# A change to a kernel

A Trainium2 kernel in raw Bass. Each change is traced through the code before it is run; then its result is given, and at the end why.

## The inputs

From the reference program:

~~~python
D_MODEL = 1024
BATCH = 1
SEQ = 1024
DEPTH = 1
D_MIX = D_MODEL
N_BRANCH = 3
LRU_HEADS = 4
LRU_BLOCK = D_MIX // LRU_HEADS
LRU_CONV_WIDTH = 4
LRU_C = 8.0
HGRN_HEADS = 8
HGRN_DK = D_MIX // HGRN_HEADS
HGRN_DV = D_MIX // HGRN_HEADS
HGRN_CHUNK = 64
GATE_CLIP = 30.0
CONF_WIDTH = 31
MEM_LEN = 256
XA_HEADS = 4
XA_HEAD_DIM = D_MODEL // XA_HEADS
D_FF = 4 * D_MODEL
EPS = 1e-6
IN_SPLIT_SIZES = (D_MIX, D_MIX,
                  D_MIX, D_MIX, D_MIX, D_MIX,
                  D_MIX, D_MIX,
                  N_BRANCH * D_MODEL)
N_IN = sum(IN_SPLIT_SIZES)
kernel_name = "hybrid_rglru_hgrn2_conformer_block"
~~~

The reference program's inputs, by name, type and shape:

~~~text
x: float32 [1, 1024, 1024]
mem: float32 [1, 256, 1024]
hgrn_lower_bounds: float32 [1, 1024]
norm_pre_mix: float32 [1, 1024]
norm_post_mix: float32 [1, 1024]
w_in: float32 [1, 1024, 11264]
lru_conv_w: float32 [1, 4, 1024]
lru_conv_b: float32 [1, 1024]
lru_wx: float32 [1, 4, 256, 256]
lru_bx: float32 [1, 1024]
lru_wa: float32 [1, 4, 256, 256]
lru_ba: float32 [1, 1024]
lru_lambda: float32 [1, 1024]
hgrn_norm_g: float32 [1, 128]
conf_dw_w: float32 [1, 31, 1024]
conf_dw_b: float32 [1, 1024]
conf_ln_g: float32 [1, 1024]
conf_ln_b: float32 [1, 1024]
w_branch: float32 [1, 3, 1024, 1024]
w_mix_out: float32 [1, 1024, 1024]
norm_pre_xa: float32 [1, 1024]
norm_post_xa: float32 [1, 1024]
mem_norm_g: float32 [1, 1024]
xa_wq: float32 [1, 1024, 1024]
xa_wkv: float32 [1, 1024, 2048]
xa_wo: float32 [1, 1024, 1024]
norm_pre_mlp: float32 [1, 1024]
norm_post_mlp: float32 [1, 1024]
mlp_w1: float32 [1, 1024, 4096]
mlp_w2: float32 [1, 4096, 1024]
~~~

## The kernel

This version passes the check below. Parts that the changes do not touch are left out, as marked.

~~~python
from contextlib import ExitStack
import concourse.bass as bass
from concourse import mybir
F32 = mybir.dt.float32
F32R = mybir.dt.float32r
U8 = mybir.dt.uint8
ACT = mybir.ActivationFunctionType
ALU = mybir.AluOpType
AX_X = mybir.AxisListType.X
P = 128
D = 1024
T = 1024
M = 256
KB = D // P
HALF = T // 2
CHUNK = 128
NCH = T // CHUNK
LEVELS = 7
CW, LW = 31, 4
# ... lines 20 to 29 left out
 LRU_BA, LRU_LAM, HG_G, CONF_B, CONF_G, CONF_LB) = range(16)
LRU_W = 16
# ... lines 32 to 36 left out
N_CONF = N_KV + 2 * KB
N_LRU = N_CONF + 2 * KB
N_HG = N_LRU + 2 * KB
N_GATE = N_HG + 4 * KB
N_BR = N_GATE + 3 * KB
N_MIX = N_BR + 2 * 3 * KB
N_Q = N_MIX + 2 * KB
N_WO = N_Q + 2 * KB
N_MLP = N_WO + 2 * KB
N_END = N_MLP + 2 * 2 * FFB * KB
W_BR = N_BR
W_MIX = W_BR + 3 * KB
W_Q = W_MIX + KB
# ... lines 50 to 55 stand in the diff
        self.eng, self.sem, self.base, self.k = eng, sem, 0, 0
    def at(self, ins):
        ins.then_inc(self.sem, 1)
        self.k += 1
        return self.base + self.k
    def wait(self, value):
        self.eng.wait_ge(self.sem, value)
    def loop(self, per, start=0):
        self.per, self.start, self.before = per, start, self.base + self.k
    def body(self, i):
        self.base, self.k = self.before + (i - self.start) * self.per, 0
    def end(self, n):
        assert self.k == self.per, (self.k, self.per)
        self.base, self.k = self.before + (n - self.start) * self.per, 0
def runs(eng, n, peel=1):
    yield from range(peel)
    with eng.Fori(peel, n) as i:
        yield i
def first(i):
    return type(i) is int and i == 0
def build(nc, xT, memT, wall, lru_gates, params, masks, ident_in, out):
    with ExitStack() as ctx:
        def sem(name):
            return ctx.enter_context(nc.semaphore(name))
        def sems(name, n=2):
            return [sem(f"{name}{i}") for i in range(n)]
        origin = -(-nc.sbuf_base // 64) * 64
        def at(name, offset, shape, dt=F32):
            return nc.alloc_sbuf_tensor_at(name, shape, dt, offset=origin + offset)
        ROW = T * 4
        HROW = HALF * 4
        ident = at("ident", 0, [P, P])
        ones = at("ones", 512, [P, P])
# ... lines 89 to 92 left out
        WGT = 1472 + 4 * KB * NP + 512 + 64
# ... lines 94 to 97 left out
        KV_SLOT = (0, 2, 1, 3)
        M0 = N_CONF // 2
        HT = WGT + 6 * ROW
# ... lines 101 to 103 left out
        CONV = HT + 16 * ROW
        PAD = CW - 1
        UB = (T + PAD + 2) * 4
        ub = [at(f"ub{p}", CONV + p * UB, [P, T + PAD]) for p in range(2)]
        sigb = at("sigb", CONV + 2 * UB, [P, T])
        cacc = [at(f"cacc{p}", CONV + 2 * UB + (1 + p) * ROW, [P, T]) for p in range(2)]
        cout = at("cout", CONV + 2 * UB + 3 * ROW, [P, T])
        gbuf = at("gbuf", CONV + 2 * UB + 4 * ROW, [P, T])
        cmu = at("cmu", CONV + 2 * UB + 5 * ROW, [P, T])
        crs = at("crs", CONV + 2 * UB + 6 * ROW, [P, T])
        ARENA = CONV + 2 * UB + 7 * ROW
# ... lines 115 to 121 stand in the diff
        mask_f = at("mask_f", ARENA + 19 * ROW, [P, LEVELS, CHUNK // 2])
        x_sb = at("x_sb", ARENA, [P, KB, T])
        mem = at("mem", ARENA + 8 * ROW, [P, KB, M])
        mem_g = at("mem_g", ARENA + 10 * ROW, [P, KB, M])
# ... lines 126 to 152 left out
                 "kr", "krt", "qpf", "state", "osq")
        hg = {}
        for i, name in enumerate(names):
# ... lines 156 to 168 stand in the diff
        rn = [at(f"rn{h}", ARENA + 19 * ROW + h * HROW, [P, HALF]) for h in range(2)]
        assert origin + ARENA + 20 * ROW <= nc.sbuf_usable_end, (origin + ARENA + 20 * ROW, nc.sbuf_usable_end)
        hx_hi = [at(f"hx_hi{h}", HT + h * 8 * ROW, [P, KB, HALF], F32R) for h in range(2)]
        hx_lo = [at(f"hx_lo{h}", HT + h * 8 * ROW + 4 * ROW, [P, KB, HALF], F32R) for h in range(2)]
        kh, kl = (at(f"k_{s}", HT + 2 * i * ROW, [P, KB, M], F32R) for i, s in enumerate(("hi", "lo")))
        vh, vl = (at(f"v_{s}", HT + (4 + 2 * i) * ROW, [P, MT, D], F32R) for i, s in enumerate(("hi", "lo")))
        prob = [at(f"prob{i}", HT + (8 + i) * ROW, [P, ST, M]) for i in range(2)]
        pt_hi = at("pt_hi", HT + 10 * ROW, [P, MT, HALF], F32R)
        pt_lo = at("pt_lo", HT + 11 * ROW, [P, MT, HALF], F32R)
        ps = [ctx.enter_context(nc.psum_tensor(f"ps{u}", [P, T], F32)) for u in range(2)]
# ... lines 179 to 184 stand in the diff
        glu_d = dram("glu_d", [KB // 2, P, T])
        conv_d = dram("conv_d", [KB, P, T])
        lru_d = dram("lru_d", [KB, P, T])
        hgrn_d = dram("hgrn_d", [KB, P, T])
        gate_d = dram("gate_d", [3 * KB, P, T])
        x_d = dram("x_d", [D, T])
        branch_d = (lru_d, hgrn_d, conv_d)
        def half_pair(d, t, h):
            return d[bass.ds(t, 2), :, h * HALF:(h + 1) * HALF].rearrange("t p n -> p t n")
        def rows_pair(d, j, h):
            return d[2 * j * P:(2 * j + 2) * P, h * HALF:(h + 1) * HALF].rearrange("(t p) n -> p t n", p=P)
        def pc(c, j):
            return par[:, bass.ds(c, 1), j]
        eps = small[:, 15:16]
        def one(d, t):
            return d[bass.ds(t, 1)].rearrange("t p n -> p (t n)")
# ... lines 201 to 205 left out
        w_split = sem("w_split")
        w_high = sem("w_high")
        mm_done = sem("mm_done")
        evac = sems("evac")
        dve_step, act_step = sem("dve_step"), sem("act_step")
        exps_ready = sem("exps_ready")
        consts_ready = sem("consts_ready")
        mem_sq_done, mem_acc_done, mem_stat, mem_rt = sem("mem_sq_done"), sem("mem_acc_done"), sem("mem_stat"), sem("mem_rt")
        mem_scaled, mem_normed = sem("mem_scaled"), sem("mem_normed")
# ... lines 215 to 221 stand in the diff
        ylru_stored = sem("ylru_stored")
        hsig, hsigq, hsigg, diag_done, lv_ready, lv_done, lv_free = (
            sem(s) for s in ("hsig", "hsigq", "hsigg", "diag_done", "lv_ready", "lv_done", "lv_free"))
        vtr_done, vtok_done, kr_ready, ktr_done, krt_done, ds_done, state_ready = (
            sem(s) for s in ("vtr_done", "vtok_done", "kr_ready", "ktr_done", "krt_done", "ds_done", "state_ready"))
# ... lines 227 to 237 stand in the diff
        hn_ready, hn_hi_done, hx_split = sem("hn_ready"), sem("hn_hi_done"), sem("hx_split")
        q_hi_done, kv_loaded = sem("q_hi_done"), sem("kv_loaded")
        sc_done, nmax_ready, exp_done, p_ready, tr_done, pt_hi_done, pt_split, pv_done, o_hi_done, o_split = (
            sem(s) for s in ("sc_done", "nmax_ready", "exp_done", "p_ready", "tr_done", "pt_hi_done", "pt_split",
                             "pv_done", "o_hi_done", "o_split"))
        relu_done, ff_hi_done, ff_split, ysq_done = (sem(s) for s in ("relu_done", "ff_hi_done", "ff_split", "ysq_done"))
        out_stored = sem("out_stored")
        block = ctx.enter_context(nc.Block())
        @block.tensor
        def _(pe):
# ... lines 248 to 251 left out
            def take(m, u):
                pe.wait_ge(w_split, 2 * (m - M0) + u + 1)
                pe.wait_ge(evac[u], m)
            def product(u, out, hi, lo, cols=slice(None)):
                for k in range(KB):
                    mm = mm3(out, w_hi[:, u, k], w_lo[:, u, k], hi[:, k, cols], lo[:, k, cols], k == 0, k == KB - 1)
                return mm
            def half_of(u, n):
                cols = slice(n * HALF, (n + 1) * HALF)
                return product(u, ps[u][:, cols], h_hi, h_lo, cols)
            def full_tile(m, u):
# ... lines 263 to 273 stand in the diff
                if n >= 2:
                    pe.wait_ge(evac[u], n // 2)
                for k in range(KB):
                    mm = nc.tensor.matmul(ps[u][:, 0:M], w_kv[:, slot, k], mem_g[:, k], start=k == 0, stop=k == KB - 1)
                mm.then_inc(mm_done, 1)
            def values_tile(n):
                slot, group, pair = KV_SLOT[n % 4], (n - KB) // 4, n % 4
# ... lines 281 to 349 left out
                def product(c, ch):
                    mm = nc.tensor.matmul(xb[:, ch], hg["vtok"][:, ch], hg["attn"][:, ch], start=True, stop=c == 0)
                    if c:
                        before = slice((c - 1) * CHUNK, c * CHUNK)
                        mm = nc.tensor.matmul(xb[:, ch], hg["state"][:, before], hg["qpf"][:, ch], start=False, stop=True)
                    return mm
# ... lines 356 to 406 left out
            def all_tokens_sum(acc, ready, count, done):
                pe.wait_ge(ready, count)
                for n in range(2):
                    cols = slice(n * HALF, (n + 1) * HALF)
                    mm = nc.tensor.matmul(xa[:, cols], ones[:], acc[:, cols], start=True, stop=True)
                mm.then_inc(done, 1)
# ... lines 413 to 434 stand in the diff
            with_norm(N_MIX + KB, hx_hi[1], hx_lo[1], 0, 1)
            pe.wait_ge(hx_split, 4)
            with_norm(N_Q, hx_hi[0], hx_lo[0], 1, 1)
# ... lines 438 to 458 left out
            def values(h, hd):
                i = h * XA_HEADS + hd
# ... lines 461 to 466 stand in the diff
                        w = slice(t * P, (t + 1) * P)
                        mm = mm3(spare[dt], vh[:, mt, w], vl[:, mt, w], pt_hi[:, mt], pt_lo[:, mt], mt == 0, mt == MT - 1)
                    mm.then_inc(pv_done, 1)
            pe.wait_ge(kv_loaded, 64)
            for h in range(2):
# ... lines 472 to 474 left out
                for hd in range(XA_HEADS):
                    if hd + 1 < XA_HEADS:
                        scores(h, hd + 1)
# ... lines 478 to 485 stand in the diff
                pe.wait_ge(hx_split, 8 + 4 * (h + 1))
                for kind, b in MLP_ORDER:
                    if kind == "up":
# ... lines 489 to 497 stand in the diff
                        pe.wait_ge(ff_split, KB * (FFB * h + b + 1))
                        with_norm(n0, hx_hi[b % 2], hx_lo[b % 2])
                    n0 += KB
            norm_stat(1, 5)
        @block.vector
        def _(dve):
            v = nc.vector
            s = Steps(dve, dve_step)
            def done(ins):
                s.wait(s.at(ins))
            def low(out, full, hi):
                return v.tensor_tensor(out, full, hi.bitcast(F32), ALU.subtract)
            def scaled(out, x, gain, r):
                return v.scalar_tensor_tensor(out, x, gain, r, ALU.mult, ALU.mult)
            def newton(y, t, total, scale):
                done(v.scalar_tensor_tensor(t, total, EPS / scale, t, ALU.add, ALU.mult))
                return v.scalar_tensor_tensor(y, t, 1.5, y, ALU.subtract, ALU.mult)
            def add(out, a, b):
                return v.tensor_tensor(out, a, b, ALU.add)
            def mul(out, a, b):
                return v.tensor_tensor(out, a, b, ALU.mult)
            def sub(out, a, b):
                return v.tensor_tensor(out, a, b, ALU.subtract)
# ... lines 521 to 602 left out
            def conv_taps(src, c, taps, base):
                for j in taps:
                    w = pc(c, CONF_W + j)
                    acc = cacc[j % 2][:]
                    if j >= 2:
                        s.wait(base + j - 1)
                        ins = v.scalar_tensor_tensor(acc, src[:, j:j + T], w, acc, ALU.mult, ALU.add)
                    elif j == 0:
                        ins = affine(acc, src[:, 0:T], w, pc(c, CONF_B))
                    else:
                        ins = v.tensor_scalar(acc, src[:, j:j + T], w, None, ALU.mult)
                    s.at(ins)
                return base + CW
# ... lines 616 to 778 left out
            with dve.Fori(1, KB) as h:
                s.body(h)
                head(h)
            s.end(KB)
# ... lines 783 to 871 stand in the diff
                if j == 0:
                    ins = add(nacc[h][:], nt[:, 0], nt[:, 1])
                else:
                    done(add(nacc[h][:], nacc[h][:], nt[:, 0]))
                    ins = add(nacc[h][:], nacc[h][:], nt[:, 1])
                if j < 3:
                    ins.then_inc(xn_used, 1)
# ... lines 879 to 881 left out
            def residual(c, pairs):
                h, gain = c % 2, (G_POST_MIX, G_POST_XA, G_POST_MLP)[c // 2]
                for j in pairs:
                    for u in range(2):
                        t = 2 * j + u
                        last = s.at(scaled(xx[h][:, t], xx[h][:, t], par[:, t, gain:gain + 1], rn[h][:]))
# ... lines 888 to 910 left out
            def beside(c, q, pair):
                h = c % 2
                pair(0)
                recip(h, q)
                residual(c, (0, 1))
                pair(1)
                residual(c, (2, 3))
                pair(2)
                if c < 4:
                    recip(h, q + 1)
                    renorm(c, (0, 1))
                pair(3)
                if c < 4:
                    renorm(c, (2, 3))
            def queries_out(h, j):
# ... lines 926 to 932 stand in the diff
            beside(1, 1, lambda j: queries_out(0, j))
            for j in range(4):
# ... lines 935 to 953 left out
            for h in range(2):
                softmax(h * XA_HEADS)
                for hd in range(XA_HEADS):
# ... lines 957 to 960 left out
                    low(pt_lo[:], xa[:].rearrange("p (m n) -> p m n", m=MT), pt_hi[:]).then_inc(pt_split, 1)
                    for dt in range(2):
                        t = 2 * hd + dt
                        dve.wait_ge(o_hi_done, 2 * i + dt + 1)
                        low(yb_lo[h][:, t], spare[dt], yb_hi[h][:, t]).then_inc(o_split, 1)
            dve.wait_ge(x_stored, 16 * 8)
# ... lines 967 to 977 stand in the diff
                    dve.wait_ge(ff_hi_done, n + 1)
                    low(hx_lo[b % 2][:, t], sqm[:, u], hx_hi[b % 2][:, t]).then_inc(ff_split, 1)
# ... lines 980 to 1007 stand in the diff
                            else:
                                done(add(nacc[h][:], nacc[h][:], sqm[:, 0]))
                                ins = add(nacc[h][:], nacc[h][:], sqm[:, 1])
# ... lines 1011 to 1017 left out
        def _(act):
            a = nc.scalar
            s = Steps(act, act_step)
            def done(ins):
                s.wait(s.at(ins))
            def copy(out, x, scale=1.0):
                return a.activation(out, x, ACT.Copy, scale=scale)
            def rsqrt(y, t, x, scale):
                done(a.activation(y, x, ACT.Abs_reciprocal_sqrt, bias=eps, scale=scale))
                return a.activation(t, y, ACT.Square, scale=(scale / 2) ** 0.5)
# ... lines 1028 to 1126 left out
            act.wait_ge(glu_stored, 16 * KB // 2)
            act.wait_ge(conv_stored, 16 * KB // 2)
            head(0)
            s.loop(1, start=1)
            with act.Fori(1, KB) as h:
                s.body(h)
# ... lines 1133 to 1151 stand in the diff
                        if r or not first(i):
                            act.wait_ge(gate_stored[u], 48 * i + 16 * r)
                        act.wait_ge(mm_done, 2 * m + u + 1)
# ... lines 1155 to 1194 stand in the diff
                h = c % 2
                act.wait_ge(x_new, 4 * c + j + 1)
# ... lines 1197 to 1206 left out
            def normed_high(c, j):
                hi = (hx_hi, yb_hi)[c // 2][c % 2]
# ... lines 1209 to 1236 left out
                    normed_high(c, 3)
            def queries_high(h, j):
# ... lines 1239 to 1245 stand in the diff
            beside(1, 1, lambda j: queries_high(0, j))
            for j in range(4):
# ... lines 1248 to 1259 left out
            for h in range(2):
                exponentials(h * XA_HEADS)
                for hd in range(XA_HEADS):
# ... lines 1263 to 1268 left out
                    copy(pt_hi[:], xa[:].rearrange("p (m n) -> p m n", m=MT)).then_inc(pt_hi_done, 1)
                    for dt in range(2):
                        act.wait_ge(pv_done, 2 * i + dt + 1)
                        copy(yb_hi[h][:, 2 * hd + dt], spare[dt]).then_inc(o_hi_done, 1)
# ... lines 1273 to 1289 stand in the diff
            for h in range(2):
# ... lines 1291 to 1306 stand in the diff
                                act.wait_ge(evac[u], m0 + j + 1)
                            a.activation(sqm[:], xx[h][:, 2 * j:2 * j + 2], ACT.Square).then_inc(ysq_done, 1)
                    m0 += KB // 2
# ... lines 1310 to 1324 left out
        def _(sp):
            def weights(m, u, shift=0):
                if type(m) is not int or m > M0:
                    sp.wait_ge(w_split, 2 * (m - M0) + u - 1)
                sp.dma_start(w_raw[:, u], wall[bass.ds(2 * m + u - shift, 1)].rearrange("o p n -> p (o n)")).then_inc(w_loaded[u], 16)
# ... lines 1330 to 1381 left out
            def hgrn_store(h):
                sp.wait_ge(hy_ready, h)
                sp.dma_start(one(hgrn_d, h - 1), hg["gg"][:]).then_inc(hy_stored, 16)
                sp.wait_ge(hy_stored, 16 * h)
            sp.sem_inc(hy_free, 1)
            for h in runs(sp, KB):
# ... lines 1388 to 1392 left out
                else:
                    hgrn_store(h)
                    sp.sem_inc(hy_free, 1)
            def gate_store(m):
# ... lines 1397 to 1446 stand in the diff
                weight_tiles(n, n + KB, shift)
            sp.wait_ge(mm_done, N_Q + KB)
            for q, buf in enumerate((kh, kl, vh, vl)):
                sp.dma_start(buf[:].bitcast(F32).rearrange("p a b -> p (a b)"), kv_d[q]).then_inc(kv_loaded, 16)
# ... lines 1451 to 1467 left out
    lx, ly, hq, hf, hi, hgate, ca, cg = (win[i] for i in range(8))
# ... lines 1469 to 1509 left out
~~~

## The check

Each version is built for the chip and then run in the instruction-level simulator with its race detector on. The run must end, and the outputs must be finite and agree with the reference within bounds. A version can fail by a data race, a semaphore race, a deadlock, NaN or inf, wrong values, a read of memory that it has not written, or a refusal by the build. The simulator fills memory that was never written with NaN and refuses most reads of bytes that still belong to an earlier tile.

## Change 1, to the kernel above

~~~diff
--- before.py
+++ after.py
@@ -50,6 +50,12 @@
 W_WO = W_Q + KB
 W_MLP = W_WO + KB
 W_END = W_MLP + 2 * FFB * KB
+BR_SPLITS = {q: (q + 4,) for q in range(20)}
+BR_SPLITS.update({4: (), 5: (8, 9), 6: (10,), 7: (11,)})
+def stage_loads(p):
+    return p // 2 + 1 if p < 8 else p // 2 - 1
+def sums_to(q):
+    return 2 * sum((i // 4) % 3 > 0 for i in range(q + 1))
 MLP_ORDER = [("up", 0), ("up", 1), ("down", 0), ("up", 2), ("down", 1), ("up", 3), ("down", 2), ("down", 3)]
 class Steps:
     def __init__(self, eng, sem):
@@ -115,7 +121,8 @@
         kv_sb = [at(f"kv{i}", CONV + 2 * i * ROW, s, F32R) for i, s in
                  enumerate(([P, KB, M], [P, KB, M], [P, MT, D], [P, MT, D]))]
         macc = at("macc", CONV, [P, KB, HALF])
-        gst = at("gst", CONV + 4 * ROW, [P, 2, HALF])
+        gst = [at(f"gst{i}", (CONV + 4 * ROW, ARENA + 18 * ROW)[i], [P, 2, HALF]) for i in range(2)]
+        cdev = at("cdev", HT + 8 * ROW, [P, KB, T])
         assert 5 * ROW <= 2 * UB + 3 * ROW
         xx = [at(f"xx{h}", CONV + h * 4 * ROW, [P, KB, HALF]) for h in range(2)]
         sqm = at("sqm", ARENA - ROW, [P, 2, HALF])
@@ -156,13 +163,13 @@
             hg[name] = at(f"hg_{name}", ARENA + i * ROW, [P, T])
         hqp = [at(f"hg_qp{i}", ARENA + 7 * ROW + i * HROW, [P, HALF]) for i in range(2)]
         hg["qs"] = at("hg_qs", CONV, [P, T])
-        hg["nw"] = at("hg_nw", CONV + ROW, [P, T])
-        assert 2 * ROW <= 2 * UB
+        hg["nw"] = at("hg_nw", CONV + 2 * UB + 6 * ROW, [P, T])
+        assert ROW <= UB
         hg["oc"] = at("hg_oc", CONV + 2 * UB + ROW, [P, T])
         hg["rt"] = at("hg_rt", CONV + 2 * UB + 2 * ROW, [P, T])
         yb_hi = [at(f"yb_hi{s}", ARENA + s * 8 * ROW, [P, KB, HALF], F32R) for s in range(2)]
         yb_lo = [at(f"yb_lo{s}", ARENA + s * 8 * ROW + 4 * ROW, [P, KB, HALF], F32R) for s in range(2)]
-        yst = at("yst", ARENA + 16 * ROW, [P, 2, HALF])
+        yst = [at(f"yst{i}", ARENA + (16 + i) * ROW, [P, 2, HALF]) for i in range(2)]
         xs = at("xs", ARENA + 16 * ROW, [P, 2, HALF])
         nt = at("nt", ARENA + 17 * ROW, [P, 2, HALF])
         nacc = [at(f"nacc{h}", ARENA + 18 * ROW + h * HROW, [P, HALF]) for h in range(2)]
@@ -179,6 +186,9 @@
         xa = ctx.enter_context(nc.psum_tensor("xa", [P, T], F32))
         xb = ctx.enter_context(nc.psum_tensor("xb", [P, T], F32))
         spare = [ps[u][:, HALF:] for u in range(2)]
+        stat = [xa[:, h * HALF:(h + 1) * HALF] for h in range(2)]
+        def half_bank(u, r):
+            return ps[u][:, r * HALF:(r + 1) * HALF]
         def dram(name, shape, dt=F32):
             return nc.dram_tensor(name, shape, dt, kind="Internal").ap()
         kv_d = [dram(f"kv_d{i}", [P, 2 * T]) for i in range(4)]
@@ -215,7 +225,7 @@
         kv_hi_done, kv_stored = sem("kv_hi_done"), sem("kv_stored")
         xsq_done, xacc_done, x_stat, x_rt = sem("xsq_done"), sem("xacc_done"), sem("x_stat"), sem("x_rt")
         h_normed, h_hi_done, h_split = sem("h_normed"), sem("h_hi_done"), sem("h_split")
-        conv_done, conv_stored, glu_stored, glu_loaded = sem("conv_done"), sem("conv_stored"), sem("glu_stored"), sem("glu_loaded")
+        conv_done, conv_stored, glu_stored, glu_loaded = sem("conv_done"), sem("conv_stored"), sem("glu_stored"), sems("glu_loaded")
         lg_loaded, lg_split, xc_ready, xc_hi_done, lru_split = (sem(s) for s in ("lg_loaded", "lg_split", "xc_ready", "xc_hi_done", "lru_split"))
         lmm_done, lgate_done, la_ready, ldec_done, lm_ready, lmult_done, ylru_ready = (
             sem(s) for s in ("lmm_done", "lgate_done", "la_ready", "ldec_done", "lm_ready", "lmult_done", "ylru_ready"))
@@ -227,11 +237,13 @@
         out_done, osq_done, oc_done, hstat_done, hrt_done, hy_ready, hy_stored, hy_free = (
             sem(s) for s in ("out_done", "osq_done", "oc_done", "hstat_done", "hrt_done", "hy_ready", "hy_stored", "hy_free"))
         gate_stored = sems("gate_stored")
-        csum_ready, cmean_mm, cmean_ready, cdev_loaded, cdev_ready, cdev_sq, cvar_ready, cvar_mm, cstd_ready = (
-            sem(s) for s in ("csum_ready", "cmean_mm", "cmean_ready", "cdev_loaded", "cdev_ready", "cdev_sq",
+        csum_ready, cmean_mm, cmean_ready, cdev_ready, cdev_sq, cvar_ready, cvar_mm, cstd_ready = (
+            sem(s) for s in ("csum_ready", "cmean_mm", "cmean_ready", "cdev_ready", "cdev_sq",
                              "cvar_ready", "cvar_mm", "cstd_ready"))
-        y_loaded, y_pre, y_hi_done, y_split = (sem(s) for s in ("y_loaded", "y_pre", "y_hi_done", "y_split"))
-        g_loaded, g_used, mg_ready, mg_hi_done, mg_split = (sem(s) for s in ("g_loaded", "g_used", "mg_ready", "mg_hi_done", "mg_split"))
+        cdev_loaded, y_loaded = sems("cdev_loaded", KB // 2), sems("y_loaded")
+        y_pre, y_hi_done, y_split = (sem(s) for s in ("y_pre", "y_hi_done", "y_split"))
+        g_loaded = sems("g_loaded")
+        g_used, mg_hi_done, mg_split = (sem(s) for s in ("g_used", "mg_hi_done", "mg_split"))
         sq_done = sem("sq_done")
         nacc_ready, nstat_done, nrt_done = sems("nacc_ready"), sems("nstat_done"), sems("nrt_done")
         xs_loaded, x_new, xnsq_done, xn_used, x_stored = (sem(s) for s in ("xs_loaded", "x_new", "xnsq_done", "xn_used", "x_stored"))
@@ -263,11 +275,15 @@
                 take(m, u)
                 half_of(u, 0)
                 half_of(u, 1).then_inc(mm_done, 1)
-            def half_tiles(m0, m1, hi, lo):
-                with pe.Fori(m0, m1) as m:
-                    for u in range(2):
-                        take(m, u)
-                        product(u, ps[u][:, 0:HALF], hi, lo).then_inc(mm_done, 1)
+            def half_pair(m, r, hi, lo):
+                for u in range(2):
+                    pe.wait_ge(w_split, 2 * m + u + 1)
+                    pe.wait_ge(evac[u], max(m - 1, N_BR // 2) if type(m) is int else m - 1)
+                    product(u, half_bank(u, r), hi, lo).then_inc(mm_done, 1)
+            def half_tiles(m0, hi, lo):
+                with pe.Fori(m0 // 2, m0 // 2 + 2) as i:
+                    for r in range(2):
+                        half_pair(2 * i + r, r, hi, lo)
             def keys_tile(n):
                 slot, u = KV_SLOT[n % 4], n % 2
                 pe.wait_ge(kvw_loaded[slot], 16 * (n // 4 + 1))
@@ -413,22 +429,27 @@
             all_tokens_sum(cmu, csum_ready, KB, cmean_mm)
             for i in range(6):
                 pe.wait_ge(y_split, 4 * (i + 1))
-                half_tiles((N_BR + KB * i) // 2, (N_BR + KB * (i + 1)) // 2, yb_hi[i % 2], yb_lo[i % 2])
-                if i == 0:
-                    all_tokens_sum(crs, cvar_ready, KB, cvar_mm)
+                if i > 1:
+                    half_tiles((N_BR + KB * i) // 2, yb_hi[i % 2], yb_lo[i % 2])
+                    continue
+                for j in range(4):
+                    half_pair(N_BR // 2 + 4 * i + j, j % 2, yb_hi[i], yb_lo[i])
+                    if i and j == 0:
+                        all_tokens_sum(crs, cvar_ready, KB, cvar_mm)
             def norm_stat(h, q):
                 pe.wait_ge(nacc_ready[h], q)
-                nc.tensor.matmul(spare[h], ones[:], nacc[h][:], start=True, stop=True).then_inc(nstat_done[h], 1)
+                nc.tensor.matmul(stat[h], ones[:], nacc[h][:], start=True, stop=True).then_inc(nstat_done[h], 1)
             def with_norm(n0, hi, lo, h=None, q=None):
                 m = n0 // 2
                 if h is None:
-                    half_tiles(m, m + 4, hi, lo)
+                    half_tiles(m, hi, lo)
                     return
-                half_tiles(m, m + 1, hi, lo)
+                half_pair(m, 0, hi, lo)
                 norm_stat(h, q)
-                half_tiles(m + 1, m + 3, hi, lo)
+                half_pair(m + 1, 1, hi, lo)
+                half_pair(m + 2, 0, hi, lo)
                 norm_stat(h, q + 1)
-                half_tiles(m + 3, m + 4, hi, lo)
+                half_pair(m + 3, 1, hi, lo)
             pe.wait_ge(mg_split, 8)
             with_norm(N_MIX, hx_hi[0], hx_lo[0])
             pe.wait_ge(mg_split, 16)
@@ -461,6 +482,9 @@
                 pe.wait_ge(pt_split, i + 1)
                 if i:
                     pe.wait_ge(o_split, 2 * i)
+                else:
+                    for u in range(2):
+                        pe.wait_ge(evac[u], N_WO // 2)
                 for dt in range(2):
                     t = 2 * hd + dt
                     for mt in range(MT):
@@ -478,8 +502,10 @@
                     probs_turn(h, hd)
                     values(h, hd)
             pe.wait_ge(o_split, 8)
-            with_norm(N_WO, yb_hi[0], yb_lo[0])
+            half_pair(N_WO // 2, 0, yb_hi[0], yb_lo[0])
             pe.wait_ge(o_split, 16)
+            for j in range(1, 4):
+                half_pair(N_WO // 2 + j, j % 2, yb_hi[0], yb_lo[0])
             with_norm(N_WO + KB, yb_hi[1], yb_lo[1], 0, 3)
             for h in range(2):
                 n0 = N_MLP + h * 2 * FFB * KB
@@ -489,9 +515,10 @@
                         if b == 0 and h == 0:
                             with_norm(n0, yb_hi[h], yb_lo[h], 1, 3)
                         elif b == 0:
-                            half_tiles(n0 // 2, n0 // 2 + 1, yb_hi[h], yb_lo[h])
+                            half_pair(n0 // 2, 0, yb_hi[h], yb_lo[h])
                             norm_stat(0, 5)
-                            half_tiles(n0 // 2 + 1, n0 // 2 + 4, yb_hi[h], yb_lo[h])
+                            for j in range(1, 4):
+                                half_pair(n0 // 2 + j, j % 2, yb_hi[h], yb_lo[h])
                         else:
                             with_norm(n0, yb_hi[h], yb_lo[h])
                     else:
@@ -783,89 +810,87 @@
             scores_out(KB - 1, LEVELS)
             states(KB)
             normed_output(KB, gated_output(KB, N_GATE // 2))
-            def split_branch(idx, j):
-                q = 4 * idx + j
-                dve.wait_ge(y_loaded, 16 * q + 16)
-                t = bass.ds(2 * j, 2)
-                if idx % 3 == 2:
-                    cols = slice((idx // 3) * HALF, (idx // 3 + 1) * HALF)
-                    for u in range(2):
-                        done(sub(yst[:, u], cmu[:, cols], yst[:, u]))
-                        mul(yst[:, u], yst[:, u], crs[:, cols]).then_inc(y_pre, 1)
-                dve.wait_ge(y_hi_done, q + 1)
-                low(yb_lo[idx % 2][:, t], yst[:], yb_hi[idx % 2][:, t]).then_inc(y_split, 1)
+            def centred(p):
+                idx, j = divmod(p, 4)
+                cols = slice((idx // 3) * HALF, (idx // 3 + 1) * HALF)
+                dve.wait_ge(cdev_ready, KB)
+                for u in range(2):
+                    mul(yst[p % 2][:, u], cdev[:, 2 * j + u, cols], crs[:, cols]).then_inc(y_pre, 1)
+            def split_branch(p):
+                idx, j = divmod(p, 4)
+                dve.wait_ge(y_hi_done, p + 1)
+                low(yb_lo[idx % 2][:, 2 * j:2 * j + 2], yst[p % 2][:], yb_hi[idx % 2][:, 2 * j:2 * j + 2]).then_inc(y_split, 1)
             v.memset(ub[0][:, 0:PAD], 0.0)
             done(v.memset(crs[:], 0.0))
-            s.loop(CW)
-            with dve.Fori(0, KB // 2) as i:
-                s.body(i)
-                dve.wait_ge(glu_loaded, 16 * i + 16)
-                last = conv_taps(ub[0], 2 * i + 1, range(CW), s.base)
+            for i in range(KB // 2):
+                dve.wait_ge(glu_loaded[i % 2], 16 * (i // 2) + 16)
+                last = conv_taps(ub[1 - i % 2], 2 * i + 1, range(CW), s.base + s.k)
                 conv_end(i + KB // 2, True, last)
-                split_branch(0, i)
-            s.end(KB // 2)
-            dve.wait_ge(cmean_ready, 1)
-            for idx in range(6):
-                h, br = idx // 3, idx % 3
-                s.loop(2 if idx in (1, 4) else 0)
-                with dve.Fori(0, KB // 2) as j:
-                    s.body(j)
-                    if idx < 5:
-                        split_branch(idx + 1, j)
-                    if idx == 0:
-                        for u, buf in enumerate((cout, gbuf)):
-                            dve.wait_ge(cdev_loaded, 32 * j + 32)
-                            sub(buf[:], buf[:], cmu[:]).then_inc(cdev_ready, 1)
-                        for u, buf in enumerate((cout, gbuf)):
-                            dve.wait_ge(cdev_sq, 2 * j + u + 1)
-                            if u:
-                                dve.wait_ge(cvar_ready, 2 * j + 1)
-                            add(crs[:], crs[:], buf[:]).then_inc(cvar_ready, 1)
-                        dve.wait_ge(cvar_ready, 2 * j + 2)
-                    m = N_BR // 2 + 4 * idx + j
-                    q = 4 * idx + j
-                    dve.wait_ge(g_loaded, 16 * q + 16)
+                split_branch(i)
+            def mixed_low(q):
+                h, j = q // 12, q % 4
+                for u in range(2):
+                    t = 2 * j + u
+                    dve.wait_ge(mg_hi_done, KB * h + t + 1)
+                    low(hx_lo[h][:, t], macc[:, t], hx_hi[h][:, t]).then_inc(mg_split, 1)
+            for q in range(24):
+                idx, j = divmod(q, 4)
+                m = N_BR // 2 + q
+                slot = gst[q % 2]
+                for p in BR_SPLITS.get(q, ()):
+                    if (p // 4) % 3 == 2:
+                        centred(p)
+                    split_branch(p)
+                if idx == 0:
+                    if j == 0:
+                        dve.wait_ge(cmean_ready, 1)
+                    dve.wait_ge(cdev_loaded[j], 16)
                     for u in range(2):
-                        dve.wait_ge(mm_done, 2 * m + u + 1)
-                        mul(gst[:, u], ps[u][:, 0:HALF], gst[:, u]).then_inc(evac[u], 1)
-                    if idx:
-                        dve.wait_ge(g_used, 8 * idx)
+                        t = 2 * j + u
+                        sub(cdev[:, t], cmu[:], cdev[:, t]).then_inc(cdev_ready, 1)
+                dve.wait_ge(g_loaded[q % 2], 16 * (q // 2) + 16)
+                for u in range(2):
+                    dve.wait_ge(mm_done, 2 * m + u + 1)
+                    out_ = slot[:, u] if idx % 3 else macc[:, 2 * j + u]
+                    mul(out_, half_bank(u, q % 2), slot[:, u]).then_inc(evac[u], 1)
+                if idx % 3:
+                    if idx % 3 == 2:
+                        dve.wait_ge(g_used, sums_to(q - 4))
                     for u in range(2):
                         dve.wait_ge(evac[u], m + 1)
-                        t = bass.ds(2 * j + u, 1)
-                        if br == 0:
-                            ins = v.tensor_copy(macc[:, t], gst[:, u])
-                        else:
-                            ins = add(macc[:, t], macc[:, t], gst[:, u])
-                        ins.then_inc(g_used, 1)
-                    if br == 2:
-                        for u in range(2):
-                            t = bass.ds(2 * j + u, 1)
-                            dve.wait_ge(mg_hi_done, KB * h + 2 * j + u + 1)
-                            low(hx_lo[h][:, t], macc[:, t], hx_hi[h][:, t]).then_inc(mg_split, 1)
-                s.end(KB // 2)
+                        t = 2 * j + u
+                        add(macc[:, t], macc[:, t], slot[:, u]).then_inc(g_used, 1)
                 if idx == 0:
+                    for u, buf in enumerate((cout, gbuf)):
+                        dve.wait_ge(cdev_sq, 2 * j + u + 1)
+                        if j or u:
+                            dve.wait_ge(cvar_ready, 2 * j + u)
+                        add(crs[:], crs[:], buf[:]).then_inc(cvar_ready, 1)
+                if ((q - 1) // 4) % 3 == 2 and q:
+                    mixed_low(q - 1)
+                if q == 4:
                     dve.wait_ge(cstd_ready, 1)
                     done(newton(crs[:], cout[:], xa[:], 1.0 / D))
+            mixed_low(23)
             def sum_out(turn, h, j):
                 n = KB * turn + 2 * j
                 for u in range(2):
                     t = 2 * j + u
                     dve.wait_ge(sq_done, n + u + 1)
                     if t == KB - 1:
-                        v.tensor_copy(xx[h][:, t], ps[u][:, 0:HALF]).then_inc(evac[u], 1)
+                        v.tensor_copy(xx[h][:, t], half_bank(u, j % 2)).then_inc(evac[u], 1)
                     if t == 0:
                         ins = v.tensor_copy(nacc[h][:], sqm[:, u])
                     else:
                         ins = add(nacc[h][:], nacc[h][:], sqm[:, u])
                     if t < KB - 1:
                         done(ins)
-                        v.tensor_copy(xx[h][:, t], ps[u][:, 0:HALF]).then_inc(evac[u], 1)
+                        v.tensor_copy(xx[h][:, t], half_bank(u, j % 2)).then_inc(evac[u], 1)
                     else:
                         ins.then_inc(nacc_ready[h], 1)
             def recip(h, q):
                 dve.wait_ge(nrt_done[h], q)
-                done(newton(rn[h][:], nacc[h][:], spare[h], 1.0 / D))
+                done(newton(rn[h][:], nacc[h][:], stat[h], 1.0 / D))
             def new_squares(c, j):
                 h = c % 2
                 dve.wait_ge(xnsq_done, 4 * c + j + 1)
@@ -926,7 +951,7 @@
                 for u in range(2):
                     t = 2 * j + u
                     dve.wait_ge(q_hi_done, KB * h + t + 1)
-                    low(yb_lo[h][:, t], ps[u][:, 0:HALF], yb_hi[h][:, t]).then_inc(evac[u], 1)
+                    low(yb_lo[h][:, t], half_bank(u, j % 2), yb_hi[h][:, t]).then_inc(evac[u], 1)
             for j in range(4):
                 sum_out(0, 0, j)
             beside(0, 1, lambda j: sum_out(1, 1, j))
@@ -967,11 +992,11 @@
             for j in range(4):
                 sum_out(2, 0, j)
             beside(2, 3, lambda j: sum_out(3, 1, j))
-            def up_out(m, h, b, j):
+            def up_out(m, h, b, j, r):
                 for u in range(2):
                     n = KB * (FFB * h + b) + 2 * j + u
                     dve.wait_ge(relu_done, n + 1)
-                    mul(sqm[:, u], sqm[:, u], ps[u][:, 0:HALF]).then_inc(evac[u], 1)
+                    mul(sqm[:, u], sqm[:, u], half_bank(u, r)).then_inc(evac[u], 1)
                 for u in range(2):
                     n = KB * (FFB * h + b) + 2 * j + u
                     t = bass.ds(2 * j + u, 1)
@@ -980,28 +1005,30 @@
             def wait_sum(m):
                 for u in range(2):
                     dve.wait_ge(evac[u], m)
-            def down_out(m, h, j):
+            def down_out(m, h, j, r):
                 for u in range(2):
                     t = bass.ds(2 * j + u, 1)
                     dve.wait_ge(mm_done, 2 * m + u + 1)
-                    add(xx[h][:, t], xx[h][:, t], ps[u][:, 0:HALF]).then_inc(evac[u], 1)
+                    add(xx[h][:, t], xx[h][:, t], half_bank(u, r)).then_inc(evac[u], 1)
             for h in range(2):
                 m0 = (N_MLP + h * 2 * FFB * KB) // 2
                 for kind, b in MLP_ORDER:
                     if kind == "up" and b == 0:
                         c = 3 + h
-                        beside(c, (3, 5)[h], lambda j: up_out(m0 + j, h, b, j))
+                        beside(c, (3, 5)[h], lambda j: up_out(m0 + j, h, b, j, j % 2))
                     elif kind == "up":
-                        with dve.Fori(0, KB // 2) as j:
-                            up_out(m0 + j, h, b, j)
+                        with dve.Fori(0, KB // 4) as i:
+                            for r in range(2):
+                                up_out(m0 + 2 * i + r, h, b, 2 * i + r, r)
                     elif 0 < b < FFB - 1:
                         wait_sum(m0)
-                        with dve.Fori(0, KB // 2) as j:
-                            down_out(m0 + j, h, j)
+                        with dve.Fori(0, KB // 4) as i:
+                            for r in range(2):
+                                down_out(m0 + 2 * i + r, h, 2 * i + r, r)
                     elif b:
                         wait_sum(m0)
                         for j in range(KB // 2):
-                            down_out(m0 + j, h, j)
+                            down_out(m0 + j, h, j, j % 2)
                             dve.wait_ge(ysq_done, 4 * h + j + 1)
                             if j == 0:
                                 done(add(nacc[h][:], sqm[:, 0], sqm[:, 1]))
@@ -1133,19 +1160,19 @@
                 head(h)
             s.end(KB)
             state_keys(KB)
-            def branch_high(idx, j):
-                q, h = 4 * idx + j, idx // 3
+            def branch_high(p):
+                idx, j = divmod(p, 4)
+                y = yst[p % 2]
                 if idx % 3 == 2:
                     for u in range(2):
-                        act.wait_ge(y_pre, KB * h + 2 * j + u + 1)
+                        act.wait_ge(y_pre, KB * (idx // 3) + 2 * j + u + 1)
                         c = 2 * j + u
-                        ins = a.activation(yst[:, u], yst[:, u], ACT.Silu, bias=pc(c, CONF_LB), scale=pc(c, CONF_G))
-                        s.at(ins)
-                    s.wait(s.base + 2)
+                        last = s.at(a.activation(y[:, u], y[:, u], ACT.Silu, bias=pc(c, CONF_LB), scale=pc(c, CONF_G)))
+                    s.wait(last)
                 else:
-                    act.wait_ge(y_loaded, 16 * q + 16)
-                copy(yb_hi[idx % 2][:, bass.ds(2 * j, 2)], yst[:]).then_inc(y_hi_done, 1)
-            for i in runs(act, 4):
+                    act.wait_ge(y_loaded[p % 2], 16 * stage_loads(p))
+                copy(yb_hi[idx % 2][:, 2 * j:2 * j + 2], y[:]).then_inc(y_hi_done, 1)
+            for i in range(4):
                 for r in range(3):
                     for u, buf in enumerate((sigb, gbuf)):
                         m = N_GATE // 2 + 3 * i + r
@@ -1155,40 +1182,47 @@
                         a.activation(buf[:], ps[u][:], ACT.Sigmoid).then_inc(evac[u], 1)
                         if first(i) and r == 0:
                             (output, output_norm)[u](KB)
-                branch_high(0, i)
+                    if r == 1:
+                        branch_high(i)
             act.wait_ge(cmean_mm, 1)
             copy(cmu[:], xa[:], 1.0 / D).then_inc(cmean_ready, 1)
-            for idx in range(6):
-                h = idx // 3
-                act.wait_ge(mm_done, N_BR + KB * idx)
-                s.loop(2 if idx in (1, 4) else 0)
-                with act.Fori(0, KB // 2) as j:
-                    s.body(j)
-                    if idx < 5:
-                        branch_high(idx + 1, j)
-                    if idx == 0:
-                        for u, buf in enumerate((cout, gbuf)):
-                            act.wait_ge(cdev_ready, 2 * j + u + 1)
-                            a.activation(buf[:], buf[:], ACT.Square).then_inc(cdev_sq, 1)
-                    if idx % 3 == 2:
-                        for u in range(2):
-                            t = bass.ds(2 * j + u, 1)
-                            act.wait_ge(g_used, KB * idx + 2 * j + u + 1)
-                            copy(hx_hi[h][:, t], macc[:, t]).then_inc(mg_hi_done, 1)
-                s.end(KB // 2)
+            def mixed_high(q):
+                h, j = q // 12, q % 4
+                for u in range(2):
+                    t = 2 * j + u
+                    act.wait_ge(g_used, sums_to(q - 1) + u + 1)
+                    copy(hx_hi[h][:, t], macc[:, t]).then_inc(mg_hi_done, 1)
+            for q in range(24):
+                idx, j = divmod(q, 4)
+                if idx and q % 4 == 0:
+                    act.wait_ge(mm_done, N_BR + KB * idx)
+                for p in BR_SPLITS.get(q, ()):
+                    branch_high(p)
                 if idx == 0:
+                    for u, buf in enumerate((cout, gbuf)):
+                        act.wait_ge(cdev_ready, 2 * j + u + 1)
+                        if j == 0:
+                            act.wait_ge((conv_stored, gate_stored[1])[u], (16 * KB, 16 * 3 * KB // 2)[u])
+                        else:
+                            act.wait_ge(cvar_ready, 2 * j - 1 + u)
+                        a.activation(buf[:], cdev[:, 2 * j + u], ACT.Square).then_inc(cdev_sq, 1)
+                if ((q - 1) // 4) % 3 == 2 and q:
+                    mixed_high(q - 1)
+                if q == 4:
                     act.wait_ge(cvar_mm, 1)
                     rsqrt(crs[:], cout[:], xa[:], 1.0 / D).then_inc(cstd_ready, 1)
+            mixed_high(23)
             def squares(turn, h, j):
                 m = (N_MIX, N_MIX + KB, N_WO, N_WO + KB)[turn] // 2 + j
                 if j == 0 and turn:
                     act.wait_ge(nacc_ready[1 - h], (0, 1, 1, 3)[turn])
                 for u in range(2):
                     act.wait_ge(mm_done, 2 * m + u + 1)
-                    a.activation(sqm[:, u], ps[u][:, 0:HALF], ACT.Square).then_inc(sq_done, 1)
+                    act.wait_ge(evac[u], m)
+                    a.activation(sqm[:, u], half_bank(u, j % 2), ACT.Square).then_inc(sq_done, 1)
             def norm_root(h, q):
                 act.wait_ge(nstat_done[h], q)
-                rsqrt(rn[h][:], nacc[h][:], spare[h], 1.0 / D).then_inc(nrt_done[h], 1)
+                rsqrt(rn[h][:], nacc[h][:], stat[h], 1.0 / D).then_inc(nrt_done[h], 1)
             def load_residual(c, j):
                 act.dma_start(xs[:], rows_pair(xT if c < 2 else x_d, j, c % 2)).then_inc(xs_loaded, 16)
             def new_x(c, j):
@@ -1239,7 +1273,7 @@
                 for u in range(2):
                     t = 2 * j + u
                     act.wait_ge(mm_done, N_Q + KB * h + t + 1)
-                    copy(yb_hi[h][:, t], ps[u][:, 0:HALF]).then_inc(q_hi_done, 1)
+                    copy(yb_hi[h][:, t], half_bank(u, j % 2)).then_inc(q_hi_done, 1)
             for j in range(4):
                 squares(0, 0, j)
             beside(0, 1, lambda j: squares(1, 1, j))
@@ -1273,17 +1307,17 @@
             for j in range(4):
                 squares(2, 0, j)
             beside(2, 3, lambda j: squares(3, 1, j))
-            def up_relu(m, h, b, j):
+            def up_relu(m, h, b, j, r):
                 for u in range(2):
                     n = KB * (FFB * h + b) + 2 * j + u
-                    if b == 0 and h == 0 and j == 0:
+                    if b == 0 and h == 0 and type(j) is int and j == 0:
                         act.wait_ge(nacc_ready[1], 3)
-                    elif b == 0 and j == 0:
+                    elif b == 0 and type(j) is int and j == 0:
                         act.wait_ge(nacc_ready[0], 5)
                     else:
                         act.wait_ge(ff_split, n - 1)
                     act.wait_ge(mm_done, 2 * m + u + 1)
-                    a.activation(sqm[:, u], ps[u][:, 0:HALF], ACT.Relu).then_inc(relu_done, 1)
+                    a.activation(sqm[:, u], half_bank(u, r), ACT.Relu).then_inc(relu_done, 1)
                 for u in range(2):
                     act.wait_ge(evac[u], m + 1)
                     copy(hx_hi[b % 2][:, bass.ds(2 * j + u, 1)], sqm[:, u]).then_inc(ff_hi_done, 1)
@@ -1291,16 +1325,19 @@
                 m0 = (N_MLP + h * 2 * FFB * KB) // 2
                 for kind, b in MLP_ORDER:
                     if kind == "up" and b == 0:
-                        beside(3 + h, (3, 5)[h], lambda j: up_relu(m0 + j, h, b, j))
+                        beside(3 + h, (3, 5)[h], lambda j: up_relu(m0 + j, h, b, j, j % 2))
                     elif kind == "up":
-                        with act.Fori(0, KB // 2) as j:
-                            up_relu(m0 + j, h, b, j)
+                        with act.Fori(0, KB // 4) as i:
+                            for r in range(2):
+                                up_relu(m0 + 2 * i + r, h, b, 2 * i + r, r)
                     elif b == 0:
                         act.wait_ge(x_stored, 16 * 16)
-                        with act.Fori(0, KB // 2) as j:
-                            for u in range(2):
-                                act.wait_ge(mm_done, 2 * (m0 + j) + u + 1)
-                                copy(xx[h][:, bass.ds(2 * j + u, 1)], ps[u][:, 0:HALF]).then_inc(evac[u], 1)
+                        with act.Fori(0, KB // 4) as i:
+                            for r in range(2):
+                                j = 2 * i + r
+                                for u in range(2):
+                                    act.wait_ge(mm_done, 2 * (m0 + j) + u + 1)
+                                    copy(xx[h][:, bass.ds(2 * j + u, 1)], half_bank(u, r)).then_inc(evac[u], 1)
                     elif b == FFB - 1:
                         for j in range(4):
                             for u in range(2):
@@ -1397,50 +1434,60 @@
                 for u, buf in enumerate((sigb, gbuf)):
                     sp.wait_ge(evac[u], m)
                     sp.dma_start(one(gate_d, 2 * m - 2 + u - N_GATE), buf[:]).then_inc(gate_stored[u], 16)
-            def load_branch(idx, j):
-                sp.dma_start(yst[:], half_pair(branch_d[idx % 3], 2 * j, idx // 3)).then_inc(y_loaded, 16)
+            def load_branch(p):
+                idx, j = divmod(p, 4)
+                if p >= 2:
+                    sp.wait_ge(y_split, p - 1)
+                sp.dma_start(yst[p % 2][:], half_pair(branch_d[idx % 3], 2 * j, idx // 3)).then_inc(y_loaded[p % 2], 16)
             def odd_conv_store(i):
                 sp.wait_ge(conv_done, KB // 2 + i)
                 sp.dma_start(one(conv_d, 2 * i - 1), cout[:]).then_inc(conv_stored, 16)
-            for i in runs(sp, KB // 2):
-                for r in range(3):
-                    m = N_GATE // 2 + 3 * i + r
+            def load_glu(i):
+                sp.dma_start(ub[1 - i % 2][:, PAD:], one(glu_d, i)).then_inc(glu_loaded[i % 2], 16)
+            sp.wait_ge(glu_stored, 16 * KB // 2)
+            load_glu(0)
+            sp.wait_ge(evac[1], N_GATE // 2 - 1)
+            load_glu(1)
+            for g in range(12):
+                m = N_GATE // 2 + g
+                for u in range(2):
+                    weights(m, u)
+                if g:
+                    gate_store(m)
+                if g == 2:
+                    hgrn_store(KB)
+                    load_branch(0)
+                    load_branch(1)
+                if g in (4, 7, 10):
+                    i = g // 3
+                    odd_conv_store(i)
+                    load_branch(i + 1)
+                    if i < 3:
+                        load_glu(i + 1)
+            for q in range(24):
+                idx, j = divmod(q, 4)
+                m = N_BR // 2 + q
+                for u in range(2):
+                    weights(m, u, 24 * (idx // 3))
+                if q == 0:
+                    gate_store(m)
+                    odd_conv_store(KB // 2)
                     for u in range(2):
-                        weights(m, u)
-                    if r or not first(i):
-                        gate_store(m)
-                    if r == (2 if first(i) else 0):
-                        if first(i):
-                            hgrn_store(KB)
-                        else:
-                            odd_conv_store(i)
-                            sp.wait_ge(y_split, i)
-                        sp.wait_ge(csum_ready, KB // 2 + i)
-                        sp.dma_start(ub[0][:, PAD:], one(glu_d, i)).then_inc(glu_loaded, 16)
-                        load_branch(0, i)
-            for idx in range(6):
-                h, br = idx // 3, idx % 3
-                for j in runs(sp, KB // 2, peel=1 if idx == 0 else 0):
-                    for u in range(2):
-                        weights(N_BR // 2 + 4 * idx + j, u, 24 * h)
-                    if idx == 0 and first(j):
-                        gate_store(N_BR // 2)
-                        odd_conv_store(KB // 2)
-                        sp.wait_ge(csum_ready, KB)
+                        sp.wait_ge(gate_stored[u], 16 * 3 * KB // 2)
+                elif q > 1:
+                    if (q - 2) // 4 % 3:
+                        sp.wait_ge(g_used, sums_to(q - 2))
+                    else:
                         for u in range(2):
-                            sp.wait_ge(gate_stored[u], 16 * 3 * KB // 2)
-                        sp.wait_ge(conv_stored, 16 * KB)
-                    else:
-                        sp.wait_ge(g_used, 2 * (4 * idx + j))
-                    sp.dma_start(gst[:], half_pair(gate_d, KB * br + 2 * j, h)).then_inc(g_loaded, 16)
-                    if idx == 0:
-                        if not first(j):
-                            sp.wait_ge(cvar_ready, 2 * j)
-                        for u, buf in enumerate((cout, gbuf)):
-                            sp.dma_start(buf[:], one(conv_d, 2 * j + u)).then_inc(cdev_loaded, 16)
-                    if idx < 5:
-                        sp.wait_ge(y_split, 4 * (idx + 1) + j)
-                        load_branch(idx + 1, j)
+                            sp.wait_ge(evac[u], m - 1)
+                sp.dma_start(gst[q % 2][:], half_pair(gate_d, KB * (idx % 3) + 2 * j, idx // 3)).then_inc(g_loaded[q % 2], 16)
+                if q == 0:
+                    sp.wait_ge(conv_stored, 16 * KB)
+                    for c in range(KB // 2):
+                        sp.dma_start(cdev[:, 2 * c:2 * c + 2], conv_d[2 * c:2 * c + 2].rearrange("t p n -> p t n")).then_inc(cdev_loaded[c], 16)
+                p = q + 5
+                if p < 20 and (p // 4) % 3 < 2:
+                    load_branch(p)
             shift = 24
             for n in (N_MIX, N_MIX + KB, N_Q, N_Q + KB):
                 shift += KB if n in (N_MIX + KB, N_Q + KB) else 0
~~~

### Trace

1. The diff in order, as alterations only.
 - Helpers: `BR_SPLITS`, `stage_loads` and `sums_to` drive a new staging schedule.
 - Buffers: `gst` becomes two slots (CONV+4 ROW, ARENA+18 ROW), `cdev` is new at HT+8 ROW, `hg["nw"]` moves onto the bytes of `crs`, and `yst` gets two slots (ARENA rows 16, 17).
 - PSUM: `stat` uses halves of `xa`, and `half_bank(u, r)` alternates the two banks of `ps[u]`.
 - Semaphores: `glu_loaded`, `y_loaded`, `g_loaded` become pairs, `cdev_loaded` four, `mg_ready` goes.
 - PE: a new `half_pair(m, r, hi, lo)` replaces `take` plus `product` in every half tile, and `norm_stat` writes `stat`.
 - DVE: odd convolutions are unrolled over `ub[1 - i % 2]`, then 24 unrolled branch steps, with bank choice by `r`.
 - ACT: `branch_high(p)` at gate r == 1, squares out of `cdev`, `mixed_high`, bank choice by `r`.
 - SP: `load_glu`, `load_branch(p)`, 12 gate steps, 24 branch steps, `cdev` loads.

2. Addresses. UB = (1024+30+2)·4 = 4224, so relative to CONV: `ub[0]` starts at 0, `ub[1]` at 4224, `sigb` 8448, `cacc` 12544 and 16640, `cout` 20736, `gbuf` 24832, `cmu` 28928, `crs` 33024, ARENA 37120. `hg["nw"]` at 2·UB+6·ROW = 33024 is exactly `crs`. Does zeroing `crs` hit a live `nw`? `done(v.memset(crs[:], 0.0))` follows `normed_output(KB, ...)` on DVE. The inner accesses of `normed_output` are left out, so only DVE's order is visible. `gst[0]` at 16384 starts where `macc` (8·512·4 = 16384 bytes) ends.

3. Early loads. `load_glu(0)` fills `ub[1]` (4344 to 8440) with `qs` at 0 to 4096, so the two are disjoint now that `nw` is gone. `load_glu(1)` fills `ub[0]` from 120 on, over `qs`, behind `sp.wait_ge(evac[1], N_GATE // 2 - 1)`. The readers of `qs` are left out, so that one stays undecided. `load_glu(2)` goes to `ub[1]` after `odd_conv_store(1)`, which waits for `conv_done` 5, the convolution that read `ub[1]`. `load_glu(3)` goes to `ub[0]` after `conv_done` 6. Semaphore values: i=2 wants `glu_loaded[0]` ≥ 32, i=3 wants `glu_loaded[1]` ≥ 32, and each sem gets two loads.

4. Branch staging counts. SP loads p = 0, 1 at g=2, then 2, 3, 4 at g = 4, 7, 10, then q+5: 5, 6, 7 at q = 0..2 and 12..19 at q = 7..14. `stage_loads(7)` = 4 matches p = 1, 3, 5, 7. `stage_loads(12)` = 5 is the fifth load of slot 0, and `stage_loads(19)` = 8 the eighth of slot 1. The slot reuse guard `y_split >= p - 1` names the completed split of p−2.

5. Does ACT block SP in the gate loop? ACT reaches `branch_high(0)` after evacuating g=1. SP at g=2 needs `evac[u] >= N_GATE//2 + 2`, which that evacuation gives, then `hgrn_store(KB)`, which ACT served at g=0 with `output` and `output_norm`. No cycle shows there.

6. `cdev` overlays HT rows 8 to 15, which the projection operands may occupy. Its load at q=0 follows `gate_store(N_BR//2)`, waiting on `evac[u]` ≥ N_BR//2, hence every gate matmul is complete. The squares into `cout` and `gbuf` at j=0 wait for `conv_stored` 128 and `gate_stored[1]` 192. SP makes 12 gate stores per u, 12·16 = 192. The removed `csum_ready` wait is replaced by `cmean_ready`, which descends from PE's `csum_ready` KB.

7. Now the PE side. The existing helper has `pe.wait_ge(w_split, 2 * (m - M0) + u + 1)`. The loader agrees: `if type(m) is not int or m > M0: sp.wait_ge(w_split, 2 * (m - M0) + u - 1)`. So `w_split` counts weight tiles from M0. The new helper has `pe.wait_ge(w_split, 2 * m + u + 1)`, with no M0. Is M0 perhaps zero? `N_CONF = N_KV + 2 * KB` and `M0 = N_CONF // 2`. With KB = 8 and N_KV not negative, M0 ≥ 8. The new wait therefore asks for at least 16 more increments than the tile it guards.

8. Could `w_split` run that far ahead? First use: `half_pair(N_BR // 2, 0, yb_hi[0], yb_lo[0])`, u=0, wants `w_split` ≥ N_BR + 1. SP meanwhile runs q=0 and q=1 with weights for N_BR/2 and N_BR/2+1. At q=2 it issues `weights(N_BR//2 + 2, u, 0)` for both u, then takes `(q - 2) // 4 % 3` = 0 and waits `evac[u] >= m - 1 = N_BR/2 + 1`.

9. Who gives that evac? Only DVE's `mul(out_, half_bank(u, 0), slot[:, u]).then_inc(evac[u], 1)` at q=0, after `dve.wait_ge(mm_done, 2 * m + u + 1)` = N_BR + 1. That `mm_done` comes from the stuck `half_pair`. Tiles that SP has loaded by then: 2·(N_BR/2 + 2 − M0) + 2 = N_BR + 6 − 2·M0, at most N_BR − 10. The splitter's lines are left out, but at one increment per tile, the count that `take` and `weights` both use, `w_split` cannot exceed N_BR − 10, below N_BR + 1.

10. Does another printed wait let PE round it? Both branches under `for i in range(6)` call `half_pair`, directly for i < 2. PE is a single program stream and nothing later on it raises `w_split`. The cycle is PE on `w_split`, SP on `evac`, DVE on `mm_done`. It depends on no timing.

11. Remaining places, briefly. `half_bank(u, r)` with the `evac >= m - 1` wait guards reuse of the same bank two tiles on, and max(m−1, N_BR//2) makes the first branch tiles wait for the last gate tile, which used both banks. Inner `mixed_high(20)` writes `hx_hi[1]` over `cdev`, but waits for sums that follow `centred(23)` on DVE. Before the first branch tile, no fault is established in printed lines; the hidden readers of `qs` remain the one open place.

12. Weighing: the missing M0 in `half_pair` stops PE at the first branch tile on every schedule, and SP and DVE then wait on PE. The `qs` overlap is only possible and cannot be shown. The forecast is that the run hangs in the branch phase.

Verdict before the run: it deadlocks (chance of passing: 3 in 100).

### Result

The version deadlocked.

~~~text
DeadlockException: Deadlock detected!
simulate(): machine quiescent with 10 timeline(s) still parked — deadlock:
  Core 0: PE waits for PL, PL waits for PE.
  The program has branches, so an instruction said to be still to come may never run.
  Core 0: PE is stuck at I-1633 (EventSemaphore, just before kernel.py:261): w_split (Sem111) is 90 and must be >= 105. PL I-11497 (TensorTensor, kernel.py:1360) adds 1 on each pass of its loop, and PL is stuck in that loop at I-11490; 1 more instruction would add to it.
  Core 0: PL is stuck at I-11490 (TensorTensor, kernel.py:1357): mm_done (Sem113) is 104 and must be >= 105. PE I-1657 (Matmult, kernel.py:263) would add 1, but comes 24 instructions after I-1633, where PE is stuck; 143 more instructions would add to it.
  Core 0: ACT is stuck at I-10091 (EventSemaphore, just before kernel.py:1208): cdev_ready (Sem180) is 2 and must be >= 3. DVE I-7753 (TensorTensor, kernel.py:547) would add 1, but comes 6 instructions after I-7742, where DVE is stuck; 5 more instructions would add to it.
  Core 0: DVE is stuck at I-7742 (TensorTensor, kernel.py:545): mm_done (Sem113) is 104 and must be >= 105. PE I-1657 (Matmult, kernel.py:263) wo
~~~

## Trying a fix

Step 7 found it. PE's `w_split` is 90 and must be >= 105, which is N_BR + 1; without `M0` = 8 the wait is 16 too high, since tile 105 needs only 89. The other printed `w_split` waits subtract `M0`. The message's DVE line is cut.

~~~diff
--- before.py
+++ after.py
@@ -278,5 +278,5 @@
             def half_pair(m, r, hi, lo):
                 for u in range(2):
-                    pe.wait_ge(w_split, 2 * m + u + 1)
+                    pe.wait_ge(w_split, 2 * (m - M0) + u + 1)
                     pe.wait_ge(evac[u], max(m - 1, N_BR // 2) if type(m) is int else m - 1)
                     product(u, half_bank(u, r), hi, lo).then_inc(mm_done, 1)
~~~

The first branch tile then waits for 89 and the count already stands at 90, so PE issues it and `mm_done` reaches 105, which frees PL and DVE. Every half tile uses this helper, with integer and loop-register m alike. The branch steps, the bank alternation and the later norms run for the first time; their printed counts and buffer reuse agree. What remains is the left-out code, including the readers of `qs`. Chance of passing: 84 in 100.

The patched version failed with a data race.

~~~text
RaceCondition: Single-core race (core 0)
WRITE(yst0_138) without proper synchronization with prior op READ(yst0_138) which is DVE instruction #1051, but this WRITE is only synchronized with DVE instructions through #1050.
Prior Instruction I-7978 : DVE TensorTensor wait:S[y_hi_done]>=19 out=[dt.float32r@yb_lo0_136_set+2048:[[4096, 128], [1, 1024]]] in=[dt.float32@yst0_138_set:[[1024, 128], [1, 1024]], dt.float32@yb_hi0_134_set+2048:[[4096, 128], [1, 1024]]] op=AluOpType.subtract  update:S[y_split]++1
Current Instruction I-7992 : DVE TensorTensor wait:S[cdev_ready]>=8 out=[dt.float32@yst0_138_set:[[1024, 128], [1, 512]]] in=[dt.float32@cdev_78_set+512:[[8192, 128], [1, 512]], dt.float32@crs_70_set+512:[[1024, 128], [1, 512]]] op=AluOpType.mult  update:S[y_pre]++1
~~~

### A second try, on top of the first

The deadlock is gone; a race that it hid now shows. The prior read waits for `y_hi_done` >= 19, so it is `split_branch(18)` at q = 14, reading `yst[0]`. The write is `centred(20)` at q = 16 into the same slot. DVE's issue order alone does not order the two. At q = 4 to 6 DVE waits on its own `evac` between such a pair, but q = 14 and 15 have idx 3, whose products go straight to `macc` without that wait. SP's `y_split >= p - 1` guard covers only loaded slots; change 1's `centred` fills a slot without it. A repair can wait there until split p - 2 has finished, which is `y_split` >= p - 1: 19 for p = 20. Inside `centred` the wait covers all eight uses.

~~~diff
--- before.py
+++ after.py
@@ -815,4 +815,5 @@
                 cols = slice((idx // 3) * HALF, (idx // 3 + 1) * HALF)
                 dve.wait_ge(cdev_ready, KB)
+                dve.wait_ge(y_split, p - 1)
                 for u in range(2):
                     mul(yst[p % 2][:, u], cdev[:, 2 * j + u, cols], crs[:, cols]).then_inc(y_pre, 1)
~~~

Split p - 2 always stands earlier on DVE, so the wait can be met, and the pending increment of split p - 1 follows the counted ones on the same engine. In the `macc` writes of q = 14 and 15 the order runs through `evac`, PE and `mm_done`. The second mixed half, norms and feed-forward steps remain to be run; their printed waits hold up, but left-out lines could still fail. Chance of passing: 80 in 100.

The patched version passed the check.

The run confirms both waits together; the patched version was not run on a chip. They cure the faults: the `centred` wait adds order only at p = 20, since own-`evac` waits at q = 4 to 6 and at q = 16 to 18 already stand between split p - 2 and refill p in the other seven uses. Whether a chip would meet the race is not shown. No part of the change is given up, and an own-`evac` wait after the idx 3 products would also serve. The first try's "printed counts and buffer reuse agree" was false: `centred(20)` refilled `yst[0]` unguarded.

## Why change 1 failed

A wait must count from the same origin as the increments. The code sets that rule: `take`, which protected the old half tiles, and `weights` both subtract `M0`. The cycle needs no special timing, so a chip would hang as well; the Trainium skill's page on debugging hangs names unsatisfiable semaphore waits as a cause.

The second fault has another rule. A slot that DVE refills may be refilled only after a wait or an explicit drain that covers its last reader, even when that reader runs on DVE too, since the race detector does not take DVE's issue order as that wait. Before the change DVE rewrote `yst` only after `y_loaded`, and each such load came after SP's wait on `y_split`. The change lets `centred` fill the slot from `cdev` without a load, so that chain was lost.

The trace in hindsight. The forecast was right. Step 7 decided it, by comparing `half_pair` with `take` and `weights`; its gap of at least 16 is exactly 16.

Step 8 is false: "At q=2 it issues `weights(N_BR//2 + 2, u, 0)` for both u". The first of these needs `w_split` ≥ 2·(54−8)+0−1 = 91, and the count stopped at 90. Step 9 is false in "Tiles that SP has loaded by then": at most 92 were loaded, not 94. Its bound that `w_split` stays at or below 94 holds.

Step 10 is false in "SP on `evac`": SP cannot reach that wait. The reported cycle is PE on `w_split` and Pool on `mm_done`.

Step 4 checked the slot guard only for SP's loads, so the trace missed that `centred` refills `yst` without it. The question about the readers of `qs` in step 3 was open on the printed lines; the patched version passed with the race detector on, so no race showed there. Step 11 is false in "the one open place": step 2 had also left the accesses to `nw`, on the bytes of `crs`, open on the printed lines, and no race showed there either.

To carry over. When a helper that waits on a running count is rewritten, recompute its first wait value with real numbers and compare it with the origin that the old helper and the producer use. Then check whether the producer can reach that value before the consumer's own next increment. When a buffer gets a new writer, check that some wait orders this writer after the slot's last reader.
